# A change to a kernel

A Trainium2 kernel in raw Bass. Each change is traced through the code before it is run; then its result is given, and at the end why.

## The inputs

From the reference program:

~~~python
D_MODEL = 1024
BATCH = 1
SEQ = 512
DEPTH = 2
DEC_BATCH = 8
DEC_SEQ = 1
PAST_LEN = 2048
PAGE_SIZE = 128
D_SSM = D_MODEL // 2
SSM_GROUP = 16
N_GROUPS = D_SSM // SSM_GROUP
SSM_N = 64
N_HEADS = 8
HEAD_DIM = 64
D_ATT = N_HEADS * HEAD_DIM
IDX_HEADS = 8
IDX_DIM = 64
INDEX_TOPK = 256
Q_BLOCK = 32
IDX_SCALE = IDX_DIM ** -0.5 * IDX_HEADS ** -0.5
ATT_SCALE = HEAD_DIM ** -0.5
D_FF = 2816
EPS = 1e-6
IN_WIDTHS = (D_SSM, D_ATT, D_ATT, D_ATT, IDX_HEADS * IDX_DIM, IDX_DIM, IDX_HEADS, D_MODEL, D_MODEL)
IN_WIDTH = sum(IN_WIDTHS)
kernel_name = "hybrid_s5_dsa_macaron_decode_step"
_gather_rows = jax.vmap(lambda rows, ids: rows[ids])
~~~

The reference program's inputs, by name, type and shape:

~~~text
x_prompt: float32 [1, 512, 1024]
x_sample: float32 [8, 1, 1024]
cache_k: float32 [2, 160, 128, 8, 64]
cache_v: float32 [2, 160, 128, 8, 64]
cache_idx_k: float32 [2, 160, 128, 64]
state_ssm_re: float32 [2, 8, 32, 64]
state_ssm_im: float32 [2, 8, 32, 64]
page_table: int32 [8, 16]
c_prompt: float32 [1, 1024]
c_sample: float32 [8, 1024]
mod_w: float32 [2, 1024, 9216]
mod_b: float32 [2, 9216]
norm_pre: float32 [2, 3, 1024]
norm_post: float32 [2, 3, 1024]
ffn1_in: float32 [2, 1024, 5632]
ffn1_out: float32 [2, 2816, 1024]
w_in: float32 [2, 1024, 4680]
ssm_log_dt: float32 [2, 32]
ssm_a_re: float32 [2, 32, 64]
ssm_a_im: float32 [2, 32, 64]
ssm_b_re: float32 [2, 32, 64, 16]
ssm_b_im: float32 [2, 32, 64, 16]
ssm_c_re: float32 [2, 32, 16, 64]
ssm_c_im: float32 [2, 32, 16, 64]
ssm_d: float32 [2, 512]
glu_w: float32 [2, 512, 1024]
glu_v: float32 [2, 512, 1024]
w_branch_attn: float32 [2, 512, 1024]
w_out: float32 [2, 1024, 1024]
ffn2_in: float32 [2, 1024, 5632]
ffn2_out: float32 [2, 2816, 1024]
~~~

## The kernel

This version passes the check below. Parts that the changes do not touch are left out, as marked.

~~~python
import concourse.bass as bass
import concourse.mybir as mybir
import numpy as np
FP32 = mybir.dt.float32
FP32R = mybir.dt.float32r
BF16 = mybir.dt.bfloat16
I32 = mybir.dt.int32
ALU = mybir.AluOpType
ACT = mybir.ActivationFunctionType
AX = mybir.AxisListType
P = 128
EPS = 1e-6
# ... lines 13 to 17 left out
        self.eng, self.sem, self.n, self.off = eng, sem, 0, None
# ... lines 19 to 22 left out
    def wait(self, back=0):
        self.eng.wait_ge(self.sem, self.n - back if self.off is None else self.off + (self.n - back))
    def step(self, ins):
        self(ins)
        self.wait()
# ... lines 28 to 39 left out
class Chunk:
    def __init__(self, base, shift, elems, in_place=False):
        self.slot, self.shift, self.elems, self.base, self.in_place = base % 4, shift, elems, base, in_place
    def number(self, plus=0):
        return self.base + plus if self.shift is None else self.shift + (self.base + plus)
# ... lines 45 to 47 left out
def build(nc, io, dims):
    (L, T, DEC, DM, DFF, DSSM, GC, NG, NS, H, HD, IH, IDX, PAST, PAGE, NPHYS, TOPK_P, TOPK_S) = dims
    KD = DM // P
    TOK = T + DEC
    HALF = TOK // 2
    TT = T // P
# ... lines 54 to 56 left out
    NPG = PAST // PAGE
    GP = NG // 2
    DA = H * HD
    HPAD = TOK
    W_U, W_Q, W_V, W_QI = 0, DSSM, DSSM + 2 * DA, DSSM + 3 * DA
    W_KI = W_QI + IH * IDX
    KIW = IDX + IH
    W_GA = W_KI + KIW
    LC = 4
# ... lines 66 to 92 left out
    def chunk(name, j, i=0, stride=0):
        base = phases[name][0] + j
        if type(i) is int:
            base += i * stride
            return Chunk(base, None, sizes[base], in_place(base)) if base < CHUNKS else None
        return Chunk(base, i * stride, sizes[base], in_place(base))
    def sb(name, shape, dt=FP32):
        return nc.alloc_sbuf_tensor(name, shape, dt)
    x_at = (nc.sbuf_base + 31) // 32 * 32
    if x_at > nc.sbuf_base:
        nc.alloc_sbuf_tensor("align", [P, x_at - nc.sbuf_base], mybir.dt.uint8)
    xT = sb("xT", [P, KD, TOK])
    h_at = (nc.sbuf_base + 31) // 32 * 32
    h_hi = nc.alloc_sbuf_tensor("h_hi", [P, KD, HPAD], FP32R)
    l_at = (nc.sbuf_base + 31) // 32 * 32
    h_lo = nc.alloc_sbuf_tensor("h_lo", [P, KD, HPAD], FP32R)
# ... lines 109 to 113 left out
    ident = sb("ident", [P, P])
    ones = sb("ones", [P, P])
    sel18 = sb("sel18", [2 * NC, NC])
    samesample = sb("samesample", [P, P])
    before = sb("before", [P, P])
# ... lines 119 to 134 left out
    iota_f = sb("iota_f", [P, P])
# ... lines 136 to 157 left out
    v_s = mr("v_s", [KIW, DA])
# ... lines 159 to 162 left out
    kout_at = mr.at
# ... lines 164 to 171 left out
    def over(name, shape, at, dt=FP32):
        return nc.alloc_sbuf_tensor_at(name, shape, dt, offset=at)
# ... lines 174 to 196 left out
    NCH = T // LC
# ... lines 198 to 213 left out
    pw = raw("pw", [P, 9, 2, GP])
    ssm_at = mix.at
    mt = mix("mt", [P, 4, T])
    ecos = over("ecos", [P, 2, GP, NCH // 2], ssm_at)
    bx_at = mix.at
    BX = mix("BX", [P, 2, 4, LC, 2 * GC])
# ... lines 220 to 238 left out
    mix.at = kk_at + LC * 2 * GC * 4 * 2
# ... lines 240 to 249 left out
    S = mix("S", [P, PAGE + 1])
# ... lines 251 to 259 left out
    E = over("E", [P, 2, GP, NCH], x_at)
# ... lines 261 to 266 left out
    BXl = over("BXl", [P, 2, 4, 2 * GC], kiout_at)
# ... lines 268 to 278 left out
    vb = tail("vb", [P, 2, 2 * DEC])
    nsel8 = tail("nsel8", [P, DEC])
    assert tail.at <= ca_at
    tail.at = ca_at
    vP = tail("vP", [P, TT, DA])
    rv_at = tail.at
    rv = tail("rv", [P, PAGE, 4 * DEC], BF16)
    eq_at = tail.at
    eq = tail("eq", [P, PAGE + 1])
    gt = over("gt", [P, PAGE + 1], fin_at)
    sl = over("sl", [P, PAGE + 1], counting_at)
    kv0_at = rv_at + 2 * T * 4
# ... lines 291 to 294 left out
    bias_at = ar.at
    bias = ar("bias", [P, TT, T])
    score_at = ar.at
    score = ar("score", [P, 2, T])
    rl_at = ar.at
    rl = ar("rl", [P, 2, T])
    A = over("A", [P, 3, PAGE, 2], pT_at)
    OH = 8
    oh = [over(f"oh{i}", [P, PAGE // OH, P], l_at + i * (PAGE // OH * P * 2), BF16) for i in range(2)]
    index_beside = {14: (0, 1), 15: (2, 3, 4), 16: (5, 6, 7), 17: (8, 9, 10), 18: (11, 12), 19: (13, 14, 15),
                    20: (16, 17), 21: (18, 19), 22: (20, 21), 23: (22, 23)}
# ... lines 306 to 319 stand in the diff
    Ex = ay("Ex", [P, DEC, 2, H])
    b64 = ay("b64", [P, 6, DEC * H])
    of_head = ay("of_head", [DEC * H, H])
    of_sample = ay("of_sample", [DEC * H, DEC])
    dg64 = ay("dg64", [DEC * H, DEC * H])
    m64 = ay("m64", [DEC * H, 1])
    nl = ay("nl", [DEC, H])
    dgr = ay("dgr", [P, 2, P])
# ... lines 328 to 335 stand in the diff
    sems = {}
    def sem(name):
        if name not in sems:
            sems[name] = nc.alloc_semaphore(name)
        return sems[name]
    with nc.Block() as block:
        consts_ready, rows_in = sem("consts_ready"), sem("rows_in")
        pool_own, dve_own0 = sem("pool_own"), sem("dve_own0")
        x_turned, c_silued, c_turned = sem("x_turned"), sem("c_silued"), sem("c_turned")
        x_copied = sem("x_copied")
# ... lines 346 to 353 left out
        def _(pool):
# ... lines 355 to 373 left out
            wide = spread[:].rearrange("p (b g) -> p b g", g=NPG)
# ... lines 375 to 425 left out
    hi_done, lo_done, chunk_used = sem("hi_done"), sem("lo_done"), sem("chunk_used")
    ev_a, ev_d = sem("ev_a"), sem("ev_d")
    act_own, dve_own = sem("act_own"), sem("dve_own")
# ... lines 429 to 438 left out
    kout_sent = [sem(f"kout_sent{q}") for q in range(2)]
    (out_done, kout_ready, rows_out, turned, ssm_in, states_out, att_s_ready) = (
        sem(n) for n in ("out_done", "kout_ready", "rows_out", "turned", "ssm_in", "states_out",
                         "att_s_ready"))
    (dt_ready, angles_asked, mag_ready, sin_ready, raw_turned, h0_ready, cx_ready, bx_ready, c_turned2,
     b_turned, bt_ready, ct_ready, bu_ready, m_ready, w_ready, p_ready, c_done, yv_ready, y_hi_ready,
     snew_ready, ys_done, st_turned) = (sem(n) for n in (
# ... lines 446 to 448 left out
    (powers_ready, ca_ready, kk_done, t4_copied, t4_ready, s_ready, fin_ready, y_lo_ready, zeros_ready, pool_step) = (
        sem(n) for n in ("powers_ready", "ca_ready", "kk_done", "t4_copied", "t4_ready", "s_ready", "fin_ready",
                         "y_lo_ready", "zeros_ready", "pool_step"))
    SSM_IN = 16 * 9
    bl_ready = sem("bl_ready")
    q_held, qb_in = sem("q_held"), [sem(f"qb_in{q}") for q in range(2)]
    fill_done, glu_used = sem("fill_done"), sem("glu_used")
    sig_ready, part_ready = sem("sig_ready"), sem("part_ready")
    x_spilled, x_back, states_sent = sem("x_spilled"), sem("x_back"), sem("states_sent")
# ... lines 458 to 464 stand in the diff
     mixf_ready, mx_hi_ready, mx_lo_ready) = (sem(n) for n in (
         "page_rows_ready", "pages_in", "smp_ready", "first_scored", "kt_turned", "kt_ready", "sc_done", "sc_used",
         "cnt_ready", "tot_ready", "lanes_ready", "lanes_summed", "rv_ready", "oh_ready", "oh_used",
         "gi_ready", "kg_used", "vg_used", "nl_ready", "nl_spread", "mx_ready", "mx_turned", "mx_spread",
         "sm_ready", "es_done", "es_ready", "es_summed", "pall_ready", "att_s_hi", "mixf_ready", "mx_hi_ready",
         "mx_lo_ready"))
    dgr_ready = sem("dgr_ready")
    w_turned, nk_used = sem("w_turned"), sem("nk_used")
    mod_added, exd_zeroed, heads_masked, att_s_done = (sem(n) for n in ("mod_added", "exd_zeroed", "heads_masked", "att_s_done"))
    ranks_ready, distances_ready = sem("ranks_ready"), sem("distances_ready")
# ... lines 475 to 486 left out
    def layer(l):
        lds = bass.ds(l, 1)
# ... lines 489 to 497 stand in the diff
                def load(ch, parts):
                    if in_place(ch.base - 4 if ch.shift is None else ch.base):
                        sp.wait_ge(chunk_used, ch.number(-3))
                    elif ch.shift is not None or ch.base >= 4:
                        sp.wait_ge(lo_done, ch.number(-3))
# ... lines 503 to 566 left out
                def glu_pair(m):
                    glu_load(2 * m)
                    glu_load(2 * m + 1)
# ... lines 570 to 595 left out
                def query(b):
                    if b >= 2:
                        sp.wait_ge(kg_used, b - 1)
                    sp.dma_start(qb[:, b % 2, :], q_hold[b:b + 1, :].partition_broadcast(P)).then_inc(qb_in[b % 2], 16)
                glu_pair(2)
                sp.wait_ge(rl_used, (TT - 1) * IH)
                sp.wait_ge(q_held, 16)
                query(0)
                query(1)
                glu_pair(3)
                glu_pair(4)
# ... lines 607 to 618 stand in the diff
                    branch(m)
                sp.wait_ge(out_done, 16 * 5)
                sp.wait_ge(states_sent, 16 * 4)
                for q in kout_sent:
# ... lines 623 to 631 left out
            def _(act):
                own = Chain(act, act_own)
                def split(ch):
                    if ch is None:
                        return
                    act.wait_ge(stage_full[ch.slot], ch.arrivals())
                    if ch.shift is not None or ch.base >= 4:
                        act.wait_ge(chunk_used, ch.number(-3))
                    nc.scalar.activation(w_hi[:, ch.slot, 0:ch.elems], stage[:, ch.slot, 0:ch.elems], ACT.Copy)\
                        .then_inc(hi_done, 1)
# ... lines 642 to 646 left out
                def square(src, n, shift=0):
# ... lines 648 to 850 left out
                for u in range(8):
# ... lines 852 to 854 left out
                    act.wait_ge(chunk_used, chunk('qk', u).number(1))
# ... lines 856 to 858 left out
                def key_rows(t):
                    act.wait_ge(turned, t + 1)
                    if t >= 2:
                        act.wait_ge(kout_sent[t % 2], 16 * (t // 2))
                    nc.scalar.activation(kout[:, t % 2, :], PS[:, 0, t % 2, :], ACT.Copy).then_inc(kout_ready, 1)
# ... lines 864 to 866 left out
                split(chunk('v', 3))
# ... lines 868 to 885 stand in the diff
                NU = TT * H
                def exps(n):
# ... lines 888 to 891 left out
                    nc.scalar.activation(ex[:, n % 2, 0:nk], lg[:, n % 2, 0:nk], ACT.Exp, bias=att1[:, 1, n:n + 1],
                                         accum_out=att1[:, 2, n:n + 1]).then_inc(ex_ready, 1)
                def turned_out(n):
# ... lines 895 to 898 left out
                    nc.scalar.activation(pT[:, n % 2, 0:nk], PS[:, 1, n % 2, 0:nk], ACT.Copy).then_inc(pt_ready, 1)
                def attended(t):
                    act.wait_ge(pv_done, (t + 1) * H)
                    nc.scalar.activation(h_hi[:, 4:8, t * P:(t + 1) * P], PS[:, 2, 0, :].rearrange("p (f q) -> p f q", f=4),
                                         ACT.Copy).then_inc(att_hi, 1)
                def half_tanh(f):
                    if f % 4 == 1:
                        act.wait_ge(fill_done, (f + 3) // 2)
                    else:
                        act.wait_ge(chunk_used, chunk('glu', f // 2).number(1))
# ... lines 909 to 915 stand in the diff
                    if n % 4 == 1:
# ... lines 917 to 922 left out
                        attended(n // H - 1)
# ... lines 924 to 936 stand in the diff
                    act.wait_ge(mixf_ready, m + 1)
                    nc.scalar.activation(mx_hi[:, m:m + 1, :], sq[:, m % 2:m % 2 + 1, :], ACT.Copy).then_inc(mx_hi_ready, 1)
                def out_tiles(i):
                    for u in range(4):
                        split(chunk('wo', u + 2, i, 4))
                        n = 8 * 3 + u
                        act.wait_ge(chunk_used, chunk('wo', u, i, 4).number(1))
# ... lines 944 to 955 left out
            def _(pe):
                def mm(out, lhsT, rhs, start=True, stop=True):
                    return nc.tensor.matmul(out, lhsT, rhs, start=start, stop=stop)
# ... lines 959 to 1079 left out
                def turn(out, in_, size, p0=0):
                    return nc.tensor.transpose(out, in_, ident[p0:p0 + size, p0:p0 + size])
# ... lines 1082 to 1334 left out
                def fill(f):
# ... lines 1336 to 1344 left out
                    pe.wait_ge(lo_done, ch.number(1))
                    for k in range(KD // 2):
                        for w, x in ((w_hi, y_hi), (w_hi, y_lo), (lows(ch), y_hi)):
# ... lines 1348 to 1353 stand in the diff
                logits(1)
                for n in range(len(units_)):
                    if n + 2 < len(units_):
                        logits(n + 2)
                    if n == 0:
                        pe.wait_ge(ev_a, evicts_a['glu'])
                    turn_scaled(n)
                    if n:
# ... lines 1362 to 1368 stand in the diff
                values(len(units_) - 1)
# ... lines 1370 to 1395 stand in the diff
                    if v >= 4:
                        pe.wait_ge(ev_d, evicts_d['br'] + v - 3)
                    tile(v % 4, [(chunk('br', v), 0, KD // 2, P)], (h_hi, h_lo), first=KD // 2)
                evicted('wo')
                pe.wait_ge(mx_lo_ready, KD)
                with pe.Fori(0, 2) as i:
                    for u in range(4):
                        pe.wait_ge(ev_a, i * 4 + (evicts_a['wo'] + u - 3))
# ... lines 1404 to 1410 left out
            def _(dve):
                own = Chain(dve, dve_own)
                def split(ch):
                    if ch is None:
                        return
                    dve.wait_ge(hi_done, ch.number(1))
                    nc.vector.tensor_tensor(lows(ch)[:, ch.slot, 0:ch.elems], stage[:, ch.slot, 0:ch.elems],
                                            w_hi[:, ch.slot, 0:ch.elems].bitcast(FP32), ALU.subtract).then_inc(lo_done, 1)
# ... lines 1419 to 1560 left out
                def tt(o, a, b, op):
                    own.step(nc.vector.tensor_tensor(o, a, b, op))
# ... lines 1563 to 1567 left out
                eye8 = ident[0:DEC, 0:DEC].unsqueeze(2).to_broadcast([DEC, DEC, IH])
# ... lines 1569 to 1679 left out
                levels = 7
                def rotations(first, end):
                    for q in range(first, end):
                        n = 1 << q
                        cn, sn = (pw[:, 2 + q, r].unsqueeze(2).to_broadcast([P, GP, n]) for r in range(2))
                        c0, s0 = E[:, 0, :, 0:n], E[:, 1, :, 0:n]
                        x1, x2 = ecos[:, 0, :, 0:n], ecos[:, 1, :, 0:n]
                        own(nc.vector.tensor_tensor(x1, c0, cn, ALU.mult))
                        tt(x2, s0, sn, ALU.mult)
                        tt(E[:, 0, :, n:2 * n], x1, x2, ALU.subtract)
# ... lines 1690 to 1695 stand in the diff
                    tt(V(16), V(14), V(15), ALU.add)
                    own.step(nc.vector.reciprocal(V(17), V(16)))
                    stt(V(18), V(12), -1.0, V(0), ALU.add, ALU.mult)
                    tt(V(19), V(13), V(1), ALU.mult)
                    tt(V(18), V(18), V(19), ALU.add)
                    tt(V(20), V(18), V(17), ALU.mult)
                    tt(V(21), V(13), V(0), ALU.mult)
                    stt(V(22), V(12), -1.0, V(1), ALU.add, ALU.mult)
                    tt(V(21), V(21), V(22), ALU.subtract)
                    tt(V(23), V(21), V(17), ALU.mult)
                    zr, zi = (V(q).unsqueeze(2).to_broadcast([P, GP, GC]) for q in (20, 23))
                    for r, (x, y, op) in enumerate(((0, 1, ALU.subtract), (1, 0, ALU.add))):
                        own(nc.vector.tensor_tensor(bbt[:, 0], braw[:, x], zr, ALU.mult))
                        tt(bbt[:, 1], braw[:, y], zi, ALU.mult)
                        tt(bb[:, r], bbt[:, 0], bbt[:, 1], op)
                halves_of_states = ((slice(0, NS), slice(0, GC)), (slice(NS, P), slice(GC, 2 * GC)))
                def powered_inputs(t, r):
                    at = slice(4 * t, 4 * t + 4)
                    if t and r == 0:
                        dve.wait_ge(b_turned, 2 * t)
                    br, bi = (bb[:, q, at, :].unsqueeze(2).to_broadcast([P, 4, LC - 1, GC]) for q in range(2))
                    pr, pi = (apr[:, q, at, :].unsqueeze(3).to_broadcast([P, 4, LC - 1, GC]) for q in range(2))
                    (x, y, op), (z, w, _) = (((br, pr, ALU.subtract), (bi, pi, None)), ((br, pi, ALU.add), (bi, pr, None)))[r]
                    own(nc.vector.tensor_tensor(btmp[:, 0], x, y, ALU.mult))
                    own.step(nc.vector.tensor_tensor(btmp[:, 1], z, w, ALU.mult))
                    for rows, ch in halves_of_states:
                        own(nc.vector.tensor_tensor(BX[rows, r, :, 0:LC - 1, ch], btmp[rows, 0], btmp[rows, 1], op))
                        last = nc.vector.tensor_copy(BX[rows, r, :, LC - 1, ch], bb[rows, r, at, :])
                        if rows.start == 0 or r == 0:
                            own(last)
                    if r == 0:
                        own.wait()
                    else:
                        last.then_inc(bx_ready, 1)
                def plain_inputs(t):
                    if t:
                        dve.wait_ge(kk_done, t)
                    for rows, ch in halves_of_states:
                        own(nc.vector.tensor_copy(BXl[rows, :, :, ch], bb[rows, :, 4 * t:4 * t + 4, :]))
                    own.wait()
                    dve.sem_inc(bl_ready, 1)
# ... lines 1737 to 1776 left out
                for u in range(4):
# ... lines 1778 to 1780 left out
                    if u == 2:
                        poles()
                        dve.wait_ge(x_spilled, 16)
                        own(nc.vector.memset(E[:, 0, :, 0:1], 1.0))
                        own.step(nc.vector.memset(E[:, 1, :, 0:1], 0.0))
                        rotations(0, 2)
# ... lines 1787 to 1811 stand in the diff
                dve.sem_inc(zeros_ready, 1)
# ... lines 1813 to 1832 left out
                for g in range(16):
                    t = g // 4
# ... lines 1835 to 1845 stand in the diff
                        own(nc.vector.tensor_scalar(wT[:].rearrange("p t h -> p (t h)"), PS[:, 3, 1, 404:404 + TT * IH], IDX_SCALE, None, ALU.mult))
                    selection_step(g)
# ... lines 1848 to 1857 stand in the diff
                        plain_inputs(t + 1)
                def sample_states():
                    dve.wait_ge(bu_ready, 4)
                    ar_, ai_ = (V(q).unsqueeze(1).to_broadcast([P, DEC, GP]) for q in (12, 13))
                    h0r, h0i = (h0T[:, r].rearrange("p (b g) -> p b g", g=GP) for r in range(2))
                    x1, x2 = (stmp[:, r].rearrange("p (b g) -> p b g", g=GP) for r in range(2))
                    for r, (u, w, op) in enumerate(((h0r, h0i, ALU.subtract), (h0i, h0r, ALU.add))):
                        dst = snew[:, r].rearrange("p (b g) -> p b g", g=GP)
# ... lines 1866 to 1950 left out
                def slots_found():
# ... lines 1952 to 1959 left out
                    nc.vector.tensor_scalar(gi[:], f16, rk[:, 64:65], None, ALU.add).then_inc(gi_ready, 1)
                def new_logits():
                    dve.wait_ge(chunk_used, chunk('v', 3).number(1))
                    own.step(nc.vector.tensor_tensor(prn[:], q_s[:], k_s[:], ALU.mult))
# ... lines 1964 to 1972 stand in the diff
                    own.step(nc.vector.reduce_sum(Lg[:, b], prk[:].rearrange("p c (h d) -> p c h d", d=HD), AX.X))
                ATT_SCALE = HD ** -0.5
# ... lines 1975 to 1990 left out
                def attended(t):
                    dve.wait_ge(att_hi, t + 1)
                    nc.vector.tensor_tensor(h_lo[:, 4:8, t * P:(t + 1) * P], PS[:, 2, 0, :].rearrange("p (f q) -> p f q", f=4),
                                            h_hi[:, 4:8, t * P:(t + 1) * P].bitcast(FP32), ALU.subtract).then_inc(att_lo, 1)
# ... lines 1995 to 1998 left out
                def gated_by_gate(f):
                    if f % 4 == 0:
                        dve.wait_ge(fill_done, (f + 2) // 2)
                    else:
                        dve.wait_ge(chunk_used, chunk('glu', f // 2 - 1).number(1))
                    nc.vector.scalar_tensor_tensor(gate_half(f), glu_out(f), 0.5, gate_half(f), ALU.mult, ALU.mult).then_inc(glu_used, 1)
                def gated_by_sigmoid(f):
                    dve.wait_ge(sig_ready, (f + 1) // 2)
# ... lines 2007 to 2014 stand in the diff
                    if n % H == 0 and n:
# ... lines 2016 to 2030 left out
                    if n == first_hot + OH:
# ... lines 2032 to 2087 stand in the diff
                    dve.wait_ge(chunk_used, chunk('br', m).number(1))
                    nc.vector.tensor_tensor(hf[:, m % 2, :].rearrange("p (b n) -> p b n", b=2), PS[:, m % 4, :, 0:HALF],
# ... lines 2090 to 2095 left out
                    nc.vector.tensor_tensor(mx_lo[:, m:m + 1, :], sq[:, m % 2:m % 2 + 1], mx_hi[:, m:m + 1, :].bitcast(FP32),
                                            ALU.subtract).then_inc(mx_lo_ready, 1)
# ... lines 2098 to 2115 left out
            def _(pool):
# ... lines 2117 to 2134 left out
                def powered_outputs(t):
# ... lines 2136 to 2140 left out
                    for k in range(0, LC, 2):
                        cr, cn = (C0[:, r, at, :].unsqueeze(2).to_broadcast([P, 4, 2, 2 * GC]) for r in range(2))
# ... lines 2143 to 2178 left out
                def rank_distances(q):
# ... lines 2180 to 2188 stand in the diff
                                   fill=-BIG, base=0, channel_multiplier=1).then_inc(causal_done, 1)
# ... lines 2190 to 2194 left out
                pool.wait_ge(ranks_ready, 1)
# ... lines 2196 to 2201 stand in the diff
                        pool.indirect_dma_start(out=buf[:, c, :], out_offset=None,
                                                in_=io[name].rearrange("l n s h d -> (l n s) (h d)"),
# ... lines 2204 to 2219 stand in the diff
        nc.all_engine_barrier()
        for name, s in sems.items():
            if not name.startswith(("pages_in", "k_in", "v_in")):
# ... lines 2223 to 2258 left out
def program(nc, shapes):
    io = {n: nc.dram_tensor(f"in_{n}", s, dt, kind="ExternalInput").ap() for n, (s, dt) in shapes.items()}
    B, T, DM = shapes['x_prompt'][0]
    DEC = shapes['x_sample'][0][0]
    L, NPHYS, PAGE, H, HD = shapes['cache_k'][0]
    IDX = shapes['cache_idx_k'][0][3]
    NG, NS = shapes['state_ssm_re'][0][2:]
    GC = shapes['ssm_b_re'][0][3]
# ... lines 2267 to 2269 left out
    IH = 8
# ... lines 2271 to 2290 left out
~~~

## The check

Each version is built for the chip and then run in the instruction-level simulator with its race detector on. The run must end, and the outputs must be finite and agree with the reference within bounds. A version can fail by a data race, a semaphore race, a deadlock, NaN or inf, wrong values, a read of memory that it has not written, or a refusal by the build. The simulator fills memory that was never written with NaN and refuses most reads of bytes that still belong to an earlier tile.

## Change 1, to the kernel above

~~~diff
--- before.py
+++ after.py
@@ -306,14 +306,13 @@
     lg_at = h_at
     lg = over("lg", [P, 2, T], lg_at)
     ex = over("ex", [P, 2, T], lg_at + 2 * T * 4)
-    K_BUFS = 3
+    KV_BUFS = 4
     ROWS = 2 * DA * 4
-    kv = [over(f"kv{i}", [P, 2, DA], at) for i, at in enumerate((
-        kv0_at, l_at, l_at + ROWS, bias_at, bias_at + ROWS, lg_at, lg_at + ROWS, rv_at))]
+    kv = [over(f"kv{i}", [P, 2, DA], at) for i, at in enumerate((kv0_at, rv_at, l_at, l_at + ROWS))]
     prk = over("prk", [P, 2, DA], ki_at)
     qb = over("qb", [P, 2, DA], rl_at)
-    Exd = over("Exd", [P, (2 * DEC + 2) * DEC * H], score_at)
-    own_head = over("own_head", [DEC * H, DA], kout_at)
+    Exd = over("Exd", [P, (2 * DEC + 2) * DEC * H], kout_at)
+    own_head = over("own_head", [DEC * H, DA], rl_at)
     prn = over("prn", [DEC, DA], l_at + KD // 2 * TOK * 4)
     ay = Region(qi_at, ylo_at)
     Lg = ay("Lg", [P, DEC, 2, H])
@@ -328,8 +327,11 @@
     sg = ay("sg", [P, 2, HALF])
     nld = ay("nld", [DEC, DEC, H])
     pnd = ay("pnd", [DEC, DEC, H])
-    sample_beside = {16 + 2 * b: b for b in range(DEC)}
+    sample_beside = {15 + b: b for b in range(DEC)}
     first_hot = 4
+    weighed = 24
+    first_value = weighed + 2
+    values_beside = {first_value: (0,), first_value + 1: (1, 2), first_value + 2: (3, 4), first_value + 3: (5, 6), first_value + 4: (7,)}
     PS = nc.alloc_psum_tensor("PS", [P, 4, 2, 512])
     def glu_out(f):
         return PS[:, 3, f % 2, 0:HALF]
@@ -458,7 +460,7 @@
     (idx_done, rl_ready, rl_used, causal_done, bias0, lg_done, neg_ready, ex_ready, pt_turned, pt_ready,
      pv_done, att_hi, att_lo) = (sem(n) for n in (
          "idx_done", "rl_ready", "rl_used", "causal_done", "bias0", "lg_done", "neg_ready", "ex_ready", "pt_turned", "pt_ready", "pv_done", "att_hi", "att_lo"))
-    k_in, v_in = ([sem(f"{n}{q}") for q in range(N)] for n, N in (("k_in", K_BUFS), ("v_in", DEC)))
+    k_in = [sem(f"k_in{q}") for q in range(KV_BUFS)]
     (page_rows_ready, pages_in, smp_ready, first_scored, kt_turned, kt_ready, sc_done, sc_used, cnt_ready, tot_ready,
      lanes_ready, lanes_summed, rv_ready, oh_ready, oh_used, gi_ready, kg_used, vg_used,
      nl_ready, nl_spread, mx_ready, mx_turned, mx_spread, sm_ready, es_done, es_ready, es_summed, pall_ready, att_s_hi,
@@ -489,9 +491,8 @@
         def rows_of(name, k0, nk, col, width):
             return W[name][lds, k0 * P if type(k0) is int else 0:(k0 + nk) * P if type(k0) is int else nk * P,
                            bass.ds(col, width)].rearrange("a (k p) n -> p (a k) n", p=P)
-        def arrived(b, bufs):
-            per_layer = 32 * len(range(b % bufs, DEC, bufs))
-            return l * per_layer + 32 * (b // bufs + 1)
+        def arrived(i):
+            return l * (32 * 2 * DEC // KV_BUFS) + 32 * (i // KV_BUFS + 1)
         with nc.Block() as block:
             @block.sync
             def _(sp):
@@ -607,12 +608,12 @@
                 glu_pair(5)
                 query(2)
                 query(3)
+                query(4)
                 glu_pair(6)
-                query(4)
                 query(5)
-                glu_pair(7)
                 query(6)
                 query(7)
+                glu_pair(7)
                 def branch(m):
                     load(chunk('br', m), rows_of('w_branch_attn', 0, KD // 2, m * P, P))
                 for m in range(3):
@@ -868,18 +869,19 @@
                 key_rows(2)
                 split(chunk('v', 4))
                 key_rows(3)
+                split(chunk('v', 5))
                 act.wait_ge(ranks_ready, 1)
                 for v in range(2):
                     for b in range(DEC):
                         last = nc.scalar.activation(rv[:, :, v * 2 * DEC + 2 * b:v * 2 * DEC + 2 * b + 2], A[:, 1 + v], ACT.Copy,
                                                     scale=owner[:, b:b + 1])
                 last.then_inc(rv_ready, 1)
-                split(chunk('v', 5))
                 act.wait_ge(fin_ready, 4)
-                act.wait_ge(chunk_used, chunk('v', 3).number(1))
-                for t in range(TT):
-                    nc.scalar.activation(vP[:, t, :], PS[:, 1 + t // 2, t % 2, :], ACT.Copy).then_inc(ev_a, 1)
-                nc.scalar.activation(v_s[0:DEC, :], PS[64:KIW, 3, 0, :], ACT.Copy).then_inc(ev_a, 1)
+                def values_out():
+                    act.wait_ge(chunk_used, chunk('v', 3).number(1))
+                    for t in range(TT):
+                        nc.scalar.activation(vP[:, t, :], PS[:, 1 + t // 2, t % 2, :], ACT.Copy).then_inc(ev_a, 1)
+                    nc.scalar.activation(v_s[0:DEC, :], PS[64:KIW, 3, 0, :], ACT.Copy).then_inc(ev_a, 1)
                 def rank_signs(q):
                     act.wait_ge(distances_ready, q + 1)
                     nc.scalar.activation(oh[q % 2][:], oh[q % 2][:], ACT.Sign).then_inc(oh_ready, 1)
@@ -909,7 +911,12 @@
                     if f >= 5:
                         act.wait_ge(part_ready, (f - 3) // 2)
                     nc.scalar.activation(sg[:, f // 2 % 2, :], glu_out(f), ACT.Tanh, scale=0.5).then_inc(sig_ready, 1)
+                def sample_weights():
+                    act.wait_ge(sm_ready, 1)
+                    nc.scalar.activation(Ex[:], Ex[:], ACT.Exp, scale=HD ** -0.5)
+                    nc.scalar.activation(b64[:, 3, :], b64[:, 3, :], ACT.Exp, scale=HD ** -0.5).then_inc(es_done, 1)
                 exps(0)
+                values_out()
                 for n in range(NU):
                     if n + 1 < NU:
                         exps(n + 1)
@@ -924,13 +931,12 @@
                     turned_out(n)
                     if 0 <= n - (first_hot - 1) < OH:
                         rank_signs(n - (first_hot - 1))
+                    if n == weighed + 1:
+                        sample_weights()
                 half_tanh(NU - 1)
                 attended(TT - 1)
-                act.wait_ge(sm_ready, 1)
-                nc.scalar.activation(Ex[:], Ex[:], ACT.Exp, scale=HD ** -0.5)
-                nc.scalar.activation(b64[:, 3, :], b64[:, 3, :], ACT.Exp, scale=HD ** -0.5).then_inc(es_done, 1)
                 act.wait_ge(att_s_done, 1)
-                last = nc.scalar.activation(h_hi[:, 4:8, T:TOK], PS[:, 1, 0, 0:4 * DEC].rearrange("p (f b) -> p f b", b=DEC), ACT.Copy)
+                last = nc.scalar.activation(h_hi[:, 4:8, T:TOK], PS[:, 2, 1, 0:4 * DEC].rearrange("p (f b) -> p f b", b=DEC), ACT.Copy)
                 last.then_inc(att_s_hi, 1)
                 for m in range(KD):
                     split(chunk('br', m + 2))
@@ -1348,6 +1354,16 @@
                             last = mm(glu_out(f), w[:, ch.slot, k * P:(k + 1) * P], x[:, k, half * HALF:(half + 1) * HALF],
                                       start=(k == 0 and w is w_hi and x is y_hi), stop=(k == KD // 2 - 1 and w is not w_hi))
                     last.then_inc(chunk_used if half else fill_done, 1)
+                sample_out = PS[0:DEC * H, 2, 1, :]
+                def new_values():
+                    pe.wait_ge(pall_ready, 1)
+                    mm(sample_out, pnd[:].rearrange("p b h -> p (b h)"), v_s[0:DEC, :], start=True, stop=False)
+                def sample_values(b):
+                    pe.wait_ge(k_in[b % KV_BUFS], arrived(DEC + b))
+                    for c in range(2):
+                        last = mm(sample_out, Exd[:, (2 * b + c) * DEC * H:(2 * b + c + 1) * DEC * H], kv[b % KV_BUFS][:, c, :],
+                                  start=False, stop=(b == DEC - 1 and c == 1))
+                    last.then_inc(vg_used, 1)
                 pe.wait_ge(rows_out, 1)
                 logits(0)
                 pe.wait_ge(kout_ready, TT)
@@ -1362,7 +1378,25 @@
                         values(n - 1)
                     if 0 <= n - first_hot < OH:
                         signed_sums(n - first_hot)
+                    if n == weighed:
+                        pe.wait_ge(mx_ready, 1)
+                        turn(PS[0:DEC * H, 2, 1, 192:192 + P], b64[:, 0, :], P).then_inc(mx_turned, 1)
+                    if n in values_beside:
+                        if n == first_value:
+                            new_values()
+                        for b in values_beside[n]:
+                            sample_values(b)
                     fill(n)
+                    if n == weighed:
+                        pe.wait_ge(mx_ready, 2)
+                        mm(PS[:, 2, 1, 320:384], ones[0:DEC * H, :], dg64[:]).then_inc(mx_spread, 1)
+                    if n == weighed + 1:
+                        pe.wait_ge(es_ready, 1)
+                        mm(PS[:, 2, 1, 384:448], ones[:], b64[:, 4, :]).then_inc(es_summed, 1)
+                    if n == first_hot + OH + 2:
+                        pe.wait_ge(gi_ready, 1)
+                        pe.wait_ge(nl_ready, 1)
+                        mm(PS[:, 2, 1, 128:128 + DEC * H], ones[0:DEC, :], nld[:].rearrange("p b h -> p (b h)")).then_inc(nl_spread, 1)
                     if n == first_hot + OH:
                         pe.wait_ge(lanes_ready, 3)
                         mm(PS[:, 2, 1, 64:64 + 4 * DEC], steps[:], rk[:, 66:66 + 4 * DEC]).then_inc(lanes_summed, 1)
@@ -1370,26 +1404,9 @@
                 pe.wait_ge(att_lo, TT)
                 pe.wait_ge(sig_ready, 2 * KD)
                 pe.wait_ge(glu_used, 2 * KD)
-                pe.wait_ge(nl_ready, 1)
-                mm(PS[:, 1, 0, 0:DEC * H], ones[0:DEC, :], nld[:].rearrange("p b h -> p (b h)")).then_inc(nl_spread, 1)
-                pe.wait_ge(mx_ready, 1)
-                turn(PS[0:DEC * H, 1, 1, 0:P], b64[:, 0, :], P).then_inc(mx_turned, 1)
-                pe.wait_ge(mx_ready, 2)
-                mm(PS[:, 2, 0, 64:128], ones[0:DEC * H, :], dg64[:]).then_inc(mx_spread, 1)
-                pe.wait_ge(es_ready, 1)
-                mm(PS[:, 3, 0, 64:128], ones[:], b64[:, 4, :]).then_inc(es_summed, 1)
-                pe.wait_ge(pall_ready, 1)
-                out = PS[0:DEC * H, 0, 0, :]
-                mm(out, pnd[:].rearrange("p b h -> p (b h)"), v_s[0:DEC, :], start=True, stop=False)
-                for b in range(DEC):
-                    pe.wait_ge(v_in[b], arrived(b, DEC))
-                    for c in range(2):
-                        last = mm(out, Exd[:, (2 * b + c) * DEC * H:(2 * b + c + 1) * DEC * H], kv[b][:, c, :],
-                                  start=False, stop=(b == DEC - 1 and c == 1))
-                last.then_inc(vg_used, 1)
                 pe.wait_ge(heads_masked, 1)
                 for f in range(4):
-                    last = mm(PS[:, 1, 0, f * DEC:(f + 1) * DEC], own_head[:, f * P:(f + 1) * P], of_sample[:])
+                    last = mm(PS[:, 2, 1, f * DEC:(f + 1) * DEC], own_head[:, f * P:(f + 1) * P], of_sample[:])
                 last.then_inc(att_s_done, 1)
                 pe.wait_ge(att_s_ready, 1)
                 for v in range(KD):
@@ -1690,6 +1707,13 @@
                         own(nc.vector.tensor_tensor(x1, c0, sn, ALU.mult))
                         tt(x2, s0, cn, ALU.mult)
                         tt(E[:, 1, :, n:2 * n], x1, x2, ALU.add)
+                def last_rotation(r):
+                    n = NCH // 2
+                    cn, sn = (pw[:, 2 + levels - 1, q].unsqueeze(2).to_broadcast([P, GP, n]) for q in ((0, 1), (1, 0))[r])
+                    x1, x2 = ecos[:, 0], ecos[:, 1]
+                    own(nc.vector.tensor_tensor(x1, E[:, 0, :, 0:n], cn, ALU.mult))
+                    tt(x2, E[:, 1, :, 0:n], sn, ALU.mult)
+                    tt(E[:, r, :, n:2 * n], x1, x2, (ALU.subtract, ALU.add)[r])
                 def held_inputs():
                     tt(V(14), V(0), V(0), ALU.mult)
                     tt(V(15), V(1), V(1), ALU.mult)
@@ -1787,25 +1811,26 @@
                     if u == 3:
                         rotations(2, 5)
                 split(chunk('ki', 2))
-                rotations(5, 6)
                 for u in range(4):
                     split(chunk('u', u + 2))
                     if u == 0:
                         dve.wait_ge(ev_a, evicts_a['ki'] + 1)
                         samples_operands()
-                        rotations(6, 7)
-                        held_inputs()
-                    if u == 1:
+                        rotations(5, 6)
                         new_keys()
-                        dve.wait_ge(h0_ready, 1)
-                        own(nc.vector.memset(BXl[:], 0.0))
-                        own.step(nc.vector.memset(BX[:], 0.0))
-                        plain_inputs(0)
                     for g in scored_beside(u):
                         weighted(g)
-                    if u == 2:
-                        powered_inputs(0, 0)
-                        powered_inputs(0, 1)
+                        if g in (0, 2):
+                            last_rotation(g // 2)
+                        if g == 5:
+                            held_inputs()
+                        if g == 7:
+                            dve.wait_ge(h0_ready, 1)
+                            own(nc.vector.memset(BXl[:], 0.0))
+                            own.step(nc.vector.memset(BX[:], 0.0))
+                            plain_inputs(0)
+                        if g in (11, 13):
+                            powered_inputs(0, (g - 11) // 2)
                 own.wait()
                 own(nc.vector.memset(T4[:], 0.0))
                 own.step(nc.vector.memset(W4[:, :, :, 0:1], 0.0))
@@ -1835,11 +1860,11 @@
                     split(chunk('gates', g + 2))
                     if g % 4 == 0:
                         products(t)
-                        if t < 3:
-                            powered_inputs(t + 1, 0)
                     if g % 4 == 1:
                         scans(t)
                     if g % 4 == 2:
+                        if t < 3:
+                            powered_inputs(t + 1, 0)
                         skipped(t)
                     if g == 13:
                         dve.wait_ge(tot_ready, 14)
@@ -1848,10 +1873,10 @@
                     if g >= 14:
                         for n in index_beside[g]:
                             head_score(n)
-                    if g % 4 == 0 and t < 3:
-                        powered_inputs(t + 1, 1)
                     if g % 4 == 1:
                         turned_back(t)
+                    if g % 4 == 2 and t < 3:
+                        powered_inputs(t + 1, 1)
                     if g % 4 == 2 and t:
                         y_lower(t - 1)
                     if g % 4 == 3 and t < 3:
@@ -1964,9 +1989,9 @@
                     own.step(nc.vector.reduce_sum(nl[:], prn[:].rearrange("p (h d) -> p h d", d=HD), AX.X))
                     nc.vector.tensor_tensor(nld[:], nl[:].unsqueeze(1).to_broadcast([DEC, DEC, H]), eye8, ALU.mult).then_inc(nl_ready, 1)
                 def key_products(b):
-                    dve.wait_ge(k_in[b % K_BUFS], arrived(b, K_BUFS))
+                    dve.wait_ge(k_in[b % KV_BUFS], arrived(b))
                     dve.wait_ge(qb_in[b % 2], 16 * (b // 2 + 1))
-                    nc.vector.tensor_tensor(prk[:], kv[b % K_BUFS][:], qb[:, b % 2, :].unsqueeze(1).to_broadcast([P, 2, DA]), ALU.mult)\
+                    nc.vector.tensor_tensor(prk[:], kv[b % KV_BUFS][:], qb[:, b % 2, :].unsqueeze(1).to_broadcast([P, 2, DA]), ALU.mult)\
                         .then_inc(kg_used, 1)
                 def key_logits(b):
                     dve.wait_ge(kg_used, b + 1)
@@ -2007,8 +2032,52 @@
                     dve.wait_ge(glu_used, (f + 1) // 2)
                     nc.vector.scalar_tensor_tensor(gate_half(f), sg[:, f // 2 % 2, :], 1.0, gate_half(f), ALU.add, ALU.mult)\
                         .then_inc(part_ready, 1)
+                square = ident[0:DEC * H, 0:DEC * H]
+                def bh(i):
+                    return b64[:, i].rearrange("p (b h) -> p b h", h=H)
+                def sample_maxima():
+                    wide = Lg[:].rearrange("p b c h -> p (b c) h")
+                    tt(wide, wide, vb[:, 0].unsqueeze(2).to_broadcast([P, 2 * DEC, H]), ALU.add)
+                    dve.wait_ge(nl_spread, 1)
+                    own(nc.vector.tensor_tensor(bh(1), PS[:, 2, 1, 128:128 + DEC * H].rearrange("p (b h) -> p b h", h=H),
+                                                vb[:, 1, 0:DEC].unsqueeze(2).to_broadcast([P, DEC, H]), ALU.add))
+                    nc.vector.tensor_tensor(bh(0), Lg[:, :, 0], Lg[:, :, 1], ALU.max).then_inc(mx_ready, 1)
+                def maxima_spread():
+                    dve.wait_ge(mx_turned, 1)
+                    own.step(nc.vector.reduce_max(m64[:], PS[0:DEC * H, 2, 1, 192:192 + P], AX.X))
+                    nc.vector.tensor_scalar(dg64[:], square, m64[:, 0:1], None, ALU.mult).then_inc(mx_ready, 1)
+                def sample_lowered():
+                    dve.wait_ge(mx_spread, 1)
+                    tt(b64[:, 2], PS[:, 2, 1, 320:384], b64[:, 1], ALU.max)
+                    own(nc.vector.tensor_tensor(b64[:, 3], b64[:, 1], b64[:, 2], ALU.subtract))
+                    for c in range(2):
+                        i = nc.vector.tensor_tensor(Ex[:, :, c], Lg[:, :, c], bh(2), ALU.subtract)
+                        if c == 0:
+                            own(i)
+                    i.then_inc(sm_ready, 1)
+                def weights_added():
+                    dve.wait_ge(es_done, 1)
+                    nc.vector.tensor_tensor(bh(4), Ex[:, :, 0], Ex[:, :, 1], ALU.add).then_inc(es_ready, 1)
+                def weights_scaled():
+                    dve.wait_ge(es_summed, 1)
+                    tt(b64[:, 5], PS[:, 2, 1, 384:448], b64[:, 3], ALU.add)
+                    own.step(nc.vector.reciprocal(b64[:, 5], b64[:, 5]))
+                    dve.wait_ge(exd_zeroed, 1)
+                    for c in range(2):
+                        diagonal = Exd[:, c * DEC * H:c * DEC * H + DEC * (2 * DEC + 1) * H]\
+                            .rearrange("p (b x) -> p b x", b=DEC)[:, :, 0:H]
+                        own(nc.vector.tensor_tensor(diagonal, Ex[:, :, c], bh(5), ALU.mult))
+                    tt(b64[:, 3], b64[:, 3], b64[:, 5], ALU.mult)
+                    nc.vector.tensor_tensor(pnd[:], b64[0:DEC, 3, :].rearrange("p (b h) -> p b h", h=H), eye8, ALU.mult)\
+                        .then_inc(pall_ready, 1)
                 lowered(0)
                 for n in range(TT * H):
+                    if n == weighed:
+                        sample_maxima()
+                    if n == weighed + 1:
+                        sample_lowered()
+                    if n == weighed + 2:
+                        weights_scaled()
                     if n + 1 < TT * H:
                         lowered(n + 1)
                     scaled_diagonal(n)
@@ -2032,56 +2101,26 @@
                         signs_summed()
                     if n == first_hot + OH + 1:
                         slots_found()
+                    if n - 1 in sample_beside:
+                        key_logits(sample_beside[n - 1])
                     if n in sample_beside:
                         key_products(sample_beside[n])
-                    if n - 1 in sample_beside:
-                        key_logits(sample_beside[n - 1])
+                    if n == weighed - 1:
+                        own(nc.vector.reduce_sum(of_head[:], square.rearrange("p (b h) -> p h b", h=H), AX.X))
+                        own(nc.vector.reduce_sum(of_sample[:], square.rearrange("p (b h) -> p b h", h=H), AX.X))
+                    if n == weighed:
+                        maxima_spread()
+                    if n == weighed + 1:
+                        weights_added()
                 split(chunk('glu', 2 * KD + 1))
                 gated_by_sigmoid(TT * H - 1)
                 attended(TT - 1)
-                dve.wait_ge(out_done, 16 * 5)
-                for q in kout_sent:
-                    dve.wait_ge(q, 16 * (TT // 2))
-                square = ident[0:DEC * H, 0:DEC * H]
-                own(nc.vector.reduce_sum(of_head[:], square.rearrange("p (b h) -> p h b", h=H), AX.X))
-                own(nc.vector.reduce_sum(of_sample[:], square.rearrange("p (b h) -> p b h", h=H), AX.X))
-                wide = Lg[:].rearrange("p b c h -> p (b c) h")
-                tt(wide, wide, vb[:, 0].unsqueeze(2).to_broadcast([P, 2 * DEC, H]), ALU.add)
-                dve.wait_ge(nl_spread, 1)
-                def bh(i):
-                    return b64[:, i].rearrange("p (b h) -> p b h", h=H)
-                own(nc.vector.tensor_tensor(bh(1), PS[:, 1, 0, 0:DEC * H].rearrange("p (b h) -> p b h", h=H),
-                                            vb[:, 1, 0:DEC].unsqueeze(2).to_broadcast([P, DEC, H]), ALU.add))
-                nc.vector.tensor_tensor(bh(0), Lg[:, :, 0], Lg[:, :, 1], ALU.max).then_inc(mx_ready, 1)
-                dve.wait_ge(mx_turned, 1)
-                own.step(nc.vector.reduce_max(m64[:], PS[0:DEC * H, 1, 1, 0:P], AX.X))
-                nc.vector.tensor_scalar(dg64[:], ident[0:DEC * H, 0:DEC * H], m64[:, 0:1], None, ALU.mult).then_inc(mx_ready, 1)
-                dve.wait_ge(mx_spread, 1)
-                tt(b64[:, 2], PS[:, 2, 0, 64:128], b64[:, 1], ALU.max)
-                own(nc.vector.tensor_tensor(b64[:, 3], b64[:, 1], b64[:, 2], ALU.subtract))
-                for c in range(2):
-                    i = nc.vector.tensor_tensor(Ex[:, :, c], Lg[:, :, c], bh(2), ALU.subtract)
-                    if c == 0:
-                        own(i)
-                i.then_inc(sm_ready, 1)
-                dve.wait_ge(es_done, 1)
-                nc.vector.tensor_tensor(bh(4), Ex[:, :, 0], Ex[:, :, 1], ALU.add).then_inc(es_ready, 1)
-                dve.wait_ge(es_summed, 1)
-                tt(b64[:, 5], PS[:, 3, 0, 64:128], b64[:, 3], ALU.add)
-                own.step(nc.vector.reciprocal(b64[:, 5], b64[:, 5]))
-                dve.wait_ge(exd_zeroed, 1)
-                for c in range(2):
-                    diagonal = Exd[:, c * DEC * H:c * DEC * H + DEC * (2 * DEC + 1) * H]\
-                        .rearrange("p (b x) -> p b x", b=DEC)[:, :, 0:H]
-                    own(nc.vector.tensor_tensor(diagonal, Ex[:, :, c], bh(5), ALU.mult))
-                tt(b64[:, 3], b64[:, 3], b64[:, 5], ALU.mult)
-                nc.vector.tensor_tensor(pnd[:], b64[0:DEC, 3, :].rearrange("p (b h) -> p b h", h=H), eye8, ALU.mult).then_inc(pall_ready, 1)
-                dve.wait_ge(vg_used, 1)
+                dve.wait_ge(vg_used, DEC)
                 nc.vector.tensor_tensor(own_head[:].rearrange("p (h d) -> p h d", d=HD),
-                                        PS[0:DEC * H, 0, 0, :].rearrange("p (h d) -> p h d", d=HD),
+                                        PS[0:DEC * H, 2, 1, :].rearrange("p (h d) -> p h d", d=HD),
                                         of_head[:].unsqueeze(2).to_broadcast([DEC * H, H, HD]), ALU.mult).then_inc(heads_masked, 1)
                 dve.wait_ge(att_s_hi, 1)
-                nc.vector.tensor_tensor(h_lo[:, 4:8, T:TOK], PS[:, 1, 0, 0:4 * DEC].rearrange("p (f b) -> p f b", b=DEC),
+                nc.vector.tensor_tensor(h_lo[:, 4:8, T:TOK], PS[:, 2, 1, 0:4 * DEC].rearrange("p (f b) -> p f b", b=DEC),
                                         h_hi[:, 4:8, T:TOK].bitcast(FP32), ALU.subtract).then_inc(att_s_ready, 1)
                 for m in range(KD):
                     split(chunk('br', m + 2))
@@ -2180,9 +2219,10 @@
                     n = PAGE // OH
                     if q >= 2:
                         pool.wait_ge(oh_used, q - 1)
-                    pool.tensor_tensor(oh[q % 2][:], iota_f[:].unsqueeze(1).to_broadcast([P, n, P]),
-                                       eq[:, q * n:(q + 1) * n].unsqueeze(2).to_broadcast([P, n, P]), ALU.subtract)\
-                        .then_inc(distances_ready, 1)
+                    for s in range(0, n, 4):
+                        last = pool.tensor_tensor(oh[q % 2][:, s:s + 4, :], iota_f[:].unsqueeze(1).to_broadcast([P, 4, P]),
+                                                  eq[:, q * n + s:q * n + s + 4].unsqueeze(2).to_broadcast([P, 4, P]), ALU.subtract)
+                    last.then_inc(distances_ready, 1)
                 pool.memset(bias[:, 0, 0:P], 0.0).then_inc(bias0, 1)
                 pool.wait_ge(bias0, 1)
                 pool.affine_select(out=bias[:, 0, 0:P], in_=bias[:, 0, 0:P], pattern=[[-1, P]], compare_op=ALU.is_ge,
@@ -2196,6 +2236,10 @@
                 pool.wait_ge(chunk_used, chunk('v', 3).number(1))
                 for q in range(OH):
                     rank_distances(q)
+                for q in kout_sent:
+                    pool.wait_ge(q, 16 * (TT // 2))
+                pool.wait_ge(out_done, 16 * 5)
+                pool.memset(Exd[:], 0.0).then_inc(exd_zeroed, 1)
                 pool.wait_ge(gi_ready, 1)
                 def gather(name, b, buf, arrived):
                     for c in range(2):
@@ -2204,16 +2248,15 @@
                                                 in_offset=bass.IndirectOffsetOnAxis(ap=gi[:, 2 * b + c:2 * b + c + 1], axis=0))\
                             .then_inc(arrived, 16)
                 for b in range(DEC):
-                    if b >= K_BUFS:
-                        pool.wait_ge(kg_used, b - K_BUFS + 1)
-                    gather('cache_k', b, kv[b % K_BUFS], k_in[b % K_BUFS])
-                pool.wait_ge(kg_used, DEC)
+                    if b >= KV_BUFS:
+                        pool.wait_ge(kg_used, b - KV_BUFS + 1)
+                    gather('cache_k', b, kv[b % KV_BUFS], k_in[b % KV_BUFS])
                 for b in range(DEC):
-                    if b == K_BUFS:
-                        pool.wait_ge(att_lo, TT)
-                        pool.wait_ge(mx_ready, 1)
-                        pool.memset(Exd[:], 0.0).then_inc(exd_zeroed, 1)
-                    gather('cache_v', b, kv[b], v_in[b])
+                    if b < KV_BUFS:
+                        pool.wait_ge(kg_used, DEC - KV_BUFS + b + 1)
+                    else:
+                        pool.wait_ge(vg_used, b - KV_BUFS + 1)
+                    gather('cache_v', b, kv[b % KV_BUFS], k_in[b % KV_BUFS])
                 sum_squares(4)
     with nc.Fori(0, L) as l:
         layer(l)
~~~

### Trace

1. Hunks in order.
   - Buffers: `kv` goes from eight to four; `Exd` moves to `kout_at`, `own_head` to `rl_at`.
   - Schedule tables: `sample_beside` becomes 15+b; `weighed`=24 and `values_beside` 26..30 are added.
   - Semaphores: `v_in` goes; `arrived(i)` counts 16 gathers over four buffers.
   - Sync queue: `query(4..7)` reordered around `glu_pair(6)` and `glu_pair(7)`.
   - Scalar: `split(v,5)` earlier, V eviction after `exps(0)`, `sample_weights` at n=25.
   - Tensor: the sample-attention tail moves into the loop, all in bank `PS[:,2,1]`.
   - Vector: last rotation split, SSM preparation respread, softmax inside the loop.
   - Pool: distances in slices of four, `Exd` memset before the gathers, new V waits.

2. Buffer bytes. `ROWS` = 2·512·4 = 4096. `rv` is 128·32·2 = 8192 bytes, and `kv0_at = rv_at + 2 * T * 4` = `rv_at`+4096, so slots 1 and 0 fill `rv` exactly and stop at `eq_at`. Slots 2 and 3 are l_at..+8192, exactly `oh0` and `oh1` (16·128·2 = 4096 each). `h_lo[:,4:8]` starts at 4·520·4 = 8320, above them, as does `prn`. May a gather overwrite `rv` or `oh` too early? Pool waits `gi_ready`, which Vector raises in `slots_found` at n=13, after `signs_summed` at n=12; the PE sums run at n=4..11. Those summing bodies are left out, but gi is computed from those results.

3. Gather counts. Each gather is two DMAs of 16. Slot 0 sees K0, K4, V0, V4: 32, 64, 96, 128. `arrived(0)`=32, `arrived(4)`=64, `arrived(8)`=96, `arrived(12)`=128, and the layer stride is 32·16/4 = 128. K4 is issued after `kg_used`≥1, so after Vector has met 32. V0 needs `DEC - KV_BUFS + 0 + 1` = 5, so product 4 has left slot 0. V4 needs `vg_used`≥1; V7 needs 4. Each threshold is met only by all increments up to that gather, so intermediate DMA completions cannot fake it.

4. Sync queue. `query(b)` waits `kg_used`≥b-1: query 4 needs 3 (Vector n=17), query 5 needs 4 (n=18), query 7 needs 6 (n=20). Could `glu_pair(6)` hold back query 5, needed at n=20? Chunk 13, even if its slot is in place, needs chunk 9 used, hence fill(19) on PE. PE at n=19 needs nothing from Vector n=20: `lowered(20)` is issued at Vector n=19. Chunks 12 and 13 are first filled at n=24, chunk 14 at n=28, so the loads blocked until n=20 are not late in a cyclic sense.

5. `Exd` at `kout_at`: 18·64·4 = 4608 bytes against `kout`'s 2·512·4 = 4096. The extra 512 bytes fall past `kout`; the layout line is left out, though `BXl` at `kiout_at` suggests the key-index output there. Pool waits both `kout_sent` at 32 and `out_done` at 80 before the memset. It has also passed `chunk_used` for v3, which follows the SSM matmuls on PE if `BXl` was what lay there. Can `out_done` depend on later work? The Sync lines from `glu_pair(2)` to `glu_pair(7)` contain no output DMA, so on that queue it is earlier; other queues are left out. No cycle is visible.

6. Scalar reorder. `exps(0)` depends on `lowered(0)`, which depends on PE `logits(0)`, issued before the loop. PE waits `ev_a` only at n=0, after `logits(2)` and before `turn_scaled(0)`. So V eviction after `exps(0)` does not feed `exps(0)`. `ex` sits on `h_hi`; V matmuls precede `logits(0)` on PE, and the Trainium skill says matmuls complete in program order, so h is no longer read. `split(v,5)` needs v2 used, independent of `ranks_ready`.

7. PE n=14: `gi_ready` comes from n=13. `nl_ready` comes from `new_logits`, whose call is left out; `prn` overlaps `h_lo[:,4]`, written by `attended(0)` around n=8, so its use must precede that. The spread writes columns 128:192 after the lane read that gi depends on.

8. n=24. Vector `sample_maxima` comes first: logits were finished at n=23 (`key_logits(7)`), and `nl_spread` at n=14. It raises `mx_ready` 1; PE transposes [128,64] to [64,128] at 192:320, runs fill(24), and waits 2. Vector reaches `maxima_spread` at the end of n=24, needing only what PE issued earlier. PE then writes 320:384, after the reduction's `own.step`, so no read of that bank is open.

9. n=25. Vector reads 320:384 and raises `sm_ready`; Scalar, after `turned_out(25)`, raises `es_done`; Vector `weights_added` raises `es_ready`; PE, after fill(25), writes 384:448. PE's `turn_scaled(25)` precedes that wait and Vector's diagonal 25 precedes `weights_added`, so the chain advances. `Ex` half 0 carries only a chain increment before `sm_ready` on half 1; Vector is strict FIFO, with that increment on the later instruction.

10. n=26. Vector `weights_scaled` waits `es_summed` (PE n=25) and `exd_zeroed` (Pool, before the gathers), then raises `pall_ready`. Only afterwards does it make diagonal 26, which PE's `turn_scaled(26)` needs; PE is not yet at `new_values`, so no ring forms.

11. The accumulation group in `PS[0:64,2,1]` is open from n=26 to n=30. A second first-matmul there would clear its written-bits. Printed bank-(2,1) writers are at n=12, 14, 24, 25; the signed sums end at n=11. Values use (2,0), transposes row 1, fills row 3. Middle trip n=28: b=3 and b=4, with V4 freed by `vg_used` 1 at n=26. Last n=30: b=7, stop at c=1, `vg_used`=8, matching Vector's `vg_used, DEC`.

12. Tail. Vector reads the bank into `own_head` at `rl_at`; `qb` there was last read at n=22. PE rewrites 0:32 after `heads_masked`; Scalar reads, then Vector after `att_s_hi`; branch tiles wait `att_s_ready`, so bank (2,1) is free for tile 2.

13. Rotation. n=64; r=0 gives c·cos − s·sin, r=1 gives c·sin + s·cos from the untouched lower half, with `pw` index 8 of 9. Both end by g=2. `ecos` shares bytes with `mt`, whose writer is left out.

14. SSM respread. `held_inputs` at g=5 precedes `plain_inputs(0)` at g=7 and `powered_inputs(0)` at g=11 and 13: producer order holds. `bl_ready` and `bx_ready` come later than before; could PE wait for them ahead of a score or ahead of `scans(t)`? The PE order there is left out. For t+1, r=0 and r=1 stay ordered and `b_turned` is still awaited.

15. Pool slices: `eq` columns q·16+s for s=0,4,8,12 cover 16; the semaphore is on the last slice, and each Q7 core works in order on its own partitions. Operand shapes [P,4,128] agree.

16. Weighing. No printed line shows a fault. The riskiest access is the long-lived group in bank (2,1), closed by `pe.wait_ge(pall_ready, 1)` at its start and `vg_used, DEC` at its end. Residual risk lies in the delayed `bl_ready`/`bx_ready` and the `ecos`/`mt` overlay, where a deadlock or race would hide in left-out lines. The forecast is a pass.

Verdict before the run: it passes the check (chance of passing: 74 in 100).

### Result

The version passed the check.

## Why change 1 passed

A near version failed with a data race:

~~~text
RaceCondition: Single-core race (core 0)
READ(prk_166) without proper synchronization with prior op WRITE(prk_166) which is DVE instruction #1145, but this READ is only synchronized with DVE instructions through #1144.
Prior Instruction I-12823 : DVE TensorTensor wait:S[qb_in1]>=16 out=[dt.float32@prk_166_set:[[1024, 128], [1, 1024]]] in=[dt.float32@kv1_163_set:[[1024, 128], [1, 1024]], dt.float32@qb_167_set+512:[[1024, 128], [0, 2], [1, 512]]] op=AluOpType.mult  update:S[kg_used]++1
[cut]
~~~

From that version to this one:

~~~diff
--- before.py
+++ after.py
@@ -2102,8 +2102,8 @@
                     if n == first_hot + OH + 1:
                         slots_found()
+                    if n - 1 in sample_beside:
+                        key_logits(sample_beside[n - 1])
                     if n in sample_beside:
                         key_products(sample_beside[n])
-                    if n - 1 in sample_beside:
-                        key_logits(sample_beside[n - 1])
                     if n == weighed - 1:
                         own(nc.vector.reduce_sum(of_head[:], square.rearrange("p (b h) -> p h b", h=H), AX.X))
~~~

The easiest place to break is the single buffer `prk`. With `sample_beside = {15 + b: b for b in range(DEC)}`, trips 16 to 22 run both `key_logits(b - 1)` and `key_products(b)`. This version calls `key_logits(sample_beside[n - 1])` first: it waits `kg_used` ≥ b, which product b-1 meets, and its reduction is an `own.step`, so the read has finished before product b overwrites `prk`.

The near version called `key_products` first. At n=16 product 1 writes `prk` (the message shows `kv1`, `qb_167_set+512`, `S[qb_in1]>=16`, so b=1) and raises `kg_used` to 2, but `key_logits(0)` waits only for 1. The reported READ, likely that reduction since the message does not name it, is synchronized through #1144, not #1145.

The deciding rule, from the message: a read on the same engine (here Vector) needs a wait or an explicit drain that covers the last write. The Trainium skill's VectorE page agrees that same-engine read-after-write is not safe by program order. Logits 0 would also be computed from product 1 (values not run).

In the old kernel `16 + 2 * b` never put both calls in one trip, so their order was harmless.

On a chip. No chip run of this version is shown, and a pass in the simulator leaves that open.

The trace in hindsight. The forecast was right, but no step tested `prk`, the buffer the near run broke. Step 8 only places `key_logits(7)` at n=23, and step 16 names bank (2,1) as riskiest. The closest support is the gather and query counting in steps 3 and 4.

False step: 4, "Chunks 12 and 13 are first filled at n=24". By the waits in `half_tanh` and `gated_by_gate`, chunk 13 is first filled at n=25; the conclusion stands. Step 6 is also false where it says "`split(v,5)` needs v2 used": the wait is `ch.number(-3)`, four chunks back, so it needs v1 used; it is still independent of `ranks_ready`.

Steps 2, 5, 7, 11, 13 and 14 rested partly on left-out lines. The pass settles, in the simulator only, the delayed `bl_ready`/`bx_ready`, the `ecos`/`mt` overlay and the 512 bytes of `Exd` past `kout`.

To carry over. When a change packs a producer and a consumer of one single-buffered tile into the same loop trip, check that the consumer of the earlier item is issued and waited for before the next producer, and that its semaphore threshold covers the last write issued.
